# A change to a kernel

A Trainium2 kernel in Tile for eight cores. Each change is traced through the code before it is run; then its result is given, and at the end why.

## The inputs

From the reference program:

~~~python
D_MODEL = 4096
BATCH = 1
SEQ = 256
DEPTH = 1
MIX_WIDTH = D_MODEL
CONV_WIDTH = MIX_WIDTH // 2
ATTN_WIDTH = MIX_WIDTH - CONV_WIDTH
HEAD_DIM = 128
N_Q_HEADS = ATTN_WIDTH // HEAD_DIM
N_KV_HEADS = max(1, N_Q_HEADS // 4)
GQA_GROUP = N_Q_HEADS // N_KV_HEADS
KV_WIDTH = N_KV_HEADS * HEAD_DIM
WINDOW = 128
BLOCK = 128
DN_ALPHA = (2.0 * DEPTH) ** 0.25
DN_BETA = (8.0 * DEPTH) ** -0.25
LN_EPS = 1e-5
NEG_INF = -1e30
OFF_CB = 0
OFF_CC = OFF_CB + CONV_WIDTH
OFF_CH = OFF_CC + CONV_WIDTH
OFF_CZ = OFF_CH + CONV_WIDTH
OFF_Q = OFF_CZ + CONV_WIDTH
OFF_K = OFF_Q + ATTN_WIDTH
OFF_V = OFF_K + KV_WIDTH
OFF_AZ = OFF_V + KV_WIDTH
PROJ_WIDTH = OFF_AZ + ATTN_WIDTH
kernel_name = "hybrid_shortconv_swa_deepnorm_encoder"
_drawn_inputs = setup_float32
def setup_float32(seed: int = 0) -> dict:
    key = jax.random.key(0)
    ks = jax.random.split(key, 10)
    x = jax.random.normal(ks[0], (BATCH, SEQ, D_MODEL), jnp.float32)
    emb_ln_g = 1.0 + 0.02 * jax.random.normal(ks[1], (D_MODEL,), jnp.float32)
    emb_ln_b = 0.02 * jax.random.normal(ks[2], (D_MODEL,), jnp.float32)
    col_scale = (jnp.ones((PROJ_WIDTH,), jnp.float32)
                 .at[OFF_CH:OFF_CZ].set(DN_BETA)
                 .at[OFF_V:OFF_AZ].set(DN_BETA))
    w_in = (jax.random.normal(ks[3], (DEPTH, D_MODEL, PROJ_WIDTH), jnp.float32)
            * (D_MODEL ** -0.5) * col_scale)
    conv_w = jax.random.normal(ks[4], (DEPTH, 3, CONV_WIDTH), jnp.float32) * (3.0 ** -0.5)
    sink = 0.5 * jax.random.normal(ks[5], (DEPTH, N_Q_HEADS), jnp.float32)
    w_out = (jax.random.normal(ks[6], (DEPTH, MIX_WIDTH, D_MODEL), jnp.float32)
             * (MIX_WIDTH ** -0.5) * DN_BETA)
    ln_g = 1.0 + 0.02 * jax.random.normal(ks[7], (DEPTH, D_MODEL), jnp.float32)
    ln_b = 0.02 * jax.random.normal(ks[8], (DEPTH, D_MODEL), jnp.float32)
    return {"x": x, "emb_ln_g": emb_ln_g, "emb_ln_b": emb_ln_b, "w_in": w_in,
            "conv_w": conv_w, "sink": sink, "w_out": w_out, "ln_g": ln_g, "ln_b": ln_b}
def setup_float32(seed=0):
    import zlib
    import numpy as np
    out = dict(_drawn_inputs(seed))
    spreads = {}
    factors = {'emb_ln_g': 2.707, 'emb_ln_b': 2.752, 'sink': 64.0, 'ln_g': 7.968, 'ln_b': 7.991}
    for name, (base, spread) in spreads.items():
        noise = np.random.default_rng([zlib.crc32(name.encode()), seed]).standard_normal(out[name].shape)
        drawn = base * np.exp(spread * noise) if base else spread * noise
        out[name] = __import__('jax').numpy.asarray(drawn.astype(out[name].dtype))
    for name, factor in factors.items():
        out[name] = (out[name] * factor).astype(out[name].dtype)
    return out
def setup_inputs():
    return {k: jnp.asarray(v).astype(jnp.bfloat16) for k, v in setup_float32(0).items()}
~~~

## The kernel

This version passes the check below.

~~~python
import numpy as np
import concourse.bass as bass
import concourse.tile as tile
from concourse import masks, mybir
from concourse.libnrt import (
    PhysicalAddress,
    get_dma_mask_from_physical,
    logical_to_physical_core_id,
)
FP32 = mybir.dt.float32
BF16 = mybir.dt.bfloat16
ALU = mybir.AluOpType
ACTF = mybir.ActivationFunctionType
AX = mybir.AxisListType
D = 4096
KT = 32
OFF_CB, OFF_CC, OFF_CH, OFF_CZ = 0, 2048, 4096, 6144
OFF_Q, OFF_K, OFF_AZ = 8192, 10240, 11264
EPS = 1e-5
ALPHA = 2.0 ** 0.25
SCALE = 128 ** -0.5
GROUPS = [list(range(8))]
ALL = ("core_a", "core_b", "hbm")
def input_shard_spec():
    return {
        "sink": (None, ALL),
        "conv_w": (None, None, ALL),
        "ln_g": (None, ALL),
        "ln_b": (None, ALL),
        "w_out": (None, None, ALL),
    }
def kernel(tc, ins, outs):
    nc = tc.nc
    x, w_in, w_out = ins["x"], ins["w_in"], ins["w_out"]
    out = outs[0]
    slopes = np.exp2(-8.0 * np.arange(1, 17, dtype=np.float32) / 16).astype(np.float32)
    slope_t = nc.inline_tensor(slopes.reshape(8, 2), name="slopes_t")
    with tc.manual_schedule(), tc.sbuf_pool(name="big", bufs=1) as big, tc.sbuf_pool(
        name="wk", bufs=2
    ) as wk, tc.psum_pool(name="acc", bufs=6) as accp, tc.psum_pool(
        name="tp", bufs=2
    ) as tpp:
        xv = x[0].rearrange("(m p) c -> p m c", p=128)
        xc = big.tile([128, 2, 2, 512], BF16, name="xc", tag="xc")
        xs = big.tile([128, 2, 384], BF16, name="xs")
        def load_x(eng, c, a=0, b=512):
            eng.dma_start(out=xc[:, c, :, a:b], in_=xv[:, :, c * 512 + a : c * 512 + b])
        gbrow = big.tile([64, 128], BF16, name="gbrow")
        load_x(nc.sync, 0, 0, 256)
        load_x(nc.scalar, 0, 256, 512)
        load_x(nc.scalar, 1, 0, 256)
        load_x(nc.scalar, 1, 256, 512)
        nc.gpsimd.dma_start(out=gbrow[0:32, :], in_=ins["emb_ln_g"].rearrange("(k c) -> k c", k=32))
        nc.gpsimd.dma_start(out=gbrow[32:64, :], in_=ins["emb_ln_b"].rearrange("(k c) -> k c", k=32))
        warm = big.tile([128, 512], BF16, name="warm", tag="sb")
        nc.vector.memset(warm[:], 0.0)
        epst = big.tile([128, 1], FP32, name="epst")
        nc.vector.memset(epst[:], EPS)
        actw = big.tile([128, 1], FP32, name="actw")
        nc.scalar.activation(actw[:], epst[:], ACTF.Copy)
        ident = big.tile([128, 128], BF16, name="ident")
        masks.make_identity(nc, ident[:])
        hall = big.tile([128, KT, 258], BF16, name="hall")
        hc = hall[:, 0:8, :]
        hB = [hall[:, 8 + 8 * j : 16 + 8 * j, :] for j in range(3)]
        stx = big.tile([128, 8, 12], FP32, name="stx")
        kvr = big.tile([128, 258], FP32, name="kvr")
        kv2 = big.tile([128, 2, 256], BF16, name="kv2")
        coll_a = tc.collective(
            replica_groups=GROUPS, stream="kv", shared_outs=[*hB, stx[:], kvr[:], kv2[:]], sems=6
        )
        cc = coll_a.__enter__()
        def hT(l):
            return hall[:, l, :]
        def arms(engines=(mybir.EngineType.Pool,)):
            for arm in tc.SwitchCoreId(list(engines), n=128):
                base = arm.logical - arm.logical % 8
                phys = [logical_to_physical_core_id(base + i, arm.node_id_4) for i in range(8)]
                mask = [get_dma_mask_from_physical(p, phys[0]) for p in phys]
                yield arm, arm.logical % 8, phys, mask
        def gather(s, dst, src):
            inc = cc.remote_dma_broadcast_einops(dst, src, remote_sem=s, repeat="R p f -> S p R f")
            cc.wait_inc(s, inc, acquire=[dst])
        def gather_pair(s, pairs):
            inc = 0
            for dst, src in pairs:
                inc += cc.remote_dma_broadcast_einops(dst, src, remote_sem=s, repeat="R p f -> S p R f")
            cc.wait_inc(s, inc, acquire=[dst for dst, _ in pairs])
        def after(later, earlier, why):
            tc.add_manual_dep(
                later.ins,
                earlier.ins.name,
                mybir.DependencyInfo(mybir.DependencyClass.Sync, mybir.DependencyReason.DATA),
                reason=why,
            )
        pid = nc.partition_id()
        qcol = pid * 256
        half = (pid // 2) % 2
        kvcol = (pid % 2) * 512 + (pid // 4) * 256
        wv = w_in[0].rearrange("(kt p) c -> p kt c", p=128)
        wslab = w_in[0][1024:4096, :].rearrange("(r j p) c -> p j r c", r=8, j=3)
        def load_w(dst, off, n, k0, k1):
            if k0 < 8:
                src = wv[:, k0:k1, bass.ds(off, n)]
            else:
                j, r0 = divmod(k0 - 8, 8)
                src = wslab[:, j, r0 : r0 + k1 - k0, bass.ds(off, n)]
            return nc.sync.dma_start(out=dst[:, k0:k1, :], in_=src)
        wq = big.tile([128, KT, 256], BF16, name="wq", tag="wq")
        wkv = big.tile([128, 16, 256], BF16, name="wkv", tag="wkv")
        waz = big.tile([128, KT, 256], BF16, name="waz", tag="waz")
        wconv = [big.tile([128, KT, 256], BF16, name=f"wc{i}") for i in range(4)]
        sink_sb = big.tile([128, 2], BF16, name="sink_sb")
        slope_sb = big.tile([128, 2], FP32, name="slope_sb")
        for c in range(2):
            load_w(wq, OFF_Q + qcol, 256, 2 * c, 2 * c + 2)
            load_w(waz, OFF_AZ + qcol, 256, 2 * c, 2 * c + 2)
            if c == 0:
                nc.sync.dma_start(out=xs[:], in_=xv[:, :, bass.ds(pid * 384 + 1024, 384)])
            early = load_w(wconv[0], OFF_CC + qcol, 256, 2 * c, 2 * c + 2)
        landed = []
        def load_group(c):
            first = None
            for w, off in ((wq, OFF_Q), (waz, OFF_AZ), (wconv[0], OFF_CC)):
                step = 2 if (c, w) == (1, wconv[0]) or (c % 2 == 0 and w is wq) else 4
                for k in range(4 * c, 4 * c + 4, step):
                    if (c, k) == (1, 6):
                        break
                    d = load_w(w, off + qcol, 256, k, k + step)
                    first = first or d
                landed.append(d)
            return first
        load_group(1)
        woA = big.tile([128, 16, 512], BF16, name="woA", tag="wq")
        woC = big.tile([128, 16, 512], BF16, name="woC", tag="waz")
        wov = w_out[0].rearrange("(kt p) c -> p kt c", p=128)
        mhalf = big.tile([128, 2], FP32, name="mhalf")
        nc.vector.memset(mhalf[:], -0.5)
        psg = accp.tile([128, 1024], BF16, name="acc")
        pslab = accp.tile([128, 1024], BF16, name="acc")
        pt1 = accp.tile([128, 1024], BF16, name="acc")
        acc = [accp.tile([128, 512], FP32, name="acc") for _ in range(6)]
        acc[4], acc[5] = acc[5], acc[4]
        def warm_mm(n, c=512):
            for i in range(n):
                nc.tensor.matmul(acc[0][:, 0:c], warm[:, 0:128], warm[:, 0:c], start=True, stop=True)
        warm_mm(5)
        warm_mm(1, 256)
        gT = big.tile([128, KT], FP32, name="gT")
        cen = big.tile([128, 2], FP32, name="cen")
        stats = big.tile([128, 2, 10, 6], FP32, name="stats")
        spare = stats[:].rearrange("p m a f -> p m (a f)")
        for m in range(2):
            nc.vector.tensor_scalar(
                spare[:, m, 0:32], xc[:, 0, m, 0:32], 1.0 / 32, None, op0=ALU.mult, op1=ALU.add, accum_out=cen[:, m : m + 1]
            )
        def center(t, ms=range(2)):
            for m in ms:
                nc.vector.tensor_scalar(t[:, m, :], t[:, m, :], cen[:, m : m + 1], None, op0=ALU.subtract)
        def transp(h, between=None):
            c = h // 2
            kts = (2 * h, 2 * h + 1)
            if h == 1:
                ps = [pt1[:, k * 256 : 256 + k * 256] for k in range(2)]
            else:
                ps = [tpp.tile([128, 1024], BF16, name="tp")[:, 0:256] for k in range(2)]
            for k in range(2):
                o = (h % 2) * 256 + k * 128
                for m in range(2):
                    nc.tensor.transpose(ps[k][:, m * 128 : (m + 1) * 128], xc[:, c, m, o : o + 128], ident[:])
            if between is not None:
                between()
            for k, kt in enumerate(kts):
                if kt in (1, 7):
                    nc.vector.tensor_scalar(hc[:, kt, 0:256], ps[k], gT[:, kt : kt + 1], None, op0=ALU.mult)
                else:
                    nc.scalar.activation(hc[:, kt, 0:256], ps[k], ACTF.Copy, scale=gT[:, kt : kt + 1])
        wtiles = [w[:, :, j * 128 : (j + 1) * 128] for w in (wq, waz, wconv[0]) for j in range(2)]
        def mm1(tiles, k0, k1):
            for i in tiles:
                for k in range(k0, k1):
                    nc.tensor.matmul(
                        acc[i][:, 0:258], wtiles[i][:, k, :], hT(k), start=(k == 0), stop=(k == KT - 1)
                    )
        mv = big.tile([128, 2, 2], FP32, name="mv")
        srow = big.tile([128, 2, 2], FP32, name="srow")
        rstd = srow[:, 1, :]
        sb = big.tile([128, 2, 256], FP32, name="sb", tag="sb")
        gaz = big.tile([128, 2, 256], FP32, name="gaz")
        strow = big.tile([128, 512], FP32, name="strow", tag="xown")
        def stat_rows():
            nc.vector.tensor_copy(stats[:, :, 2:10, :], stx[:].rearrange("p r (m f) -> p m r f", m=2))
            for m in range(2):
                nc.vector.bn_aggr(mv[:, m, :], stats[:, m])
            veps = big.tile([128, 2], FP32, name="veps")
            nc.vector.tensor_scalar(veps[:], mv[:, :, 1], EPS, None, op0=ALU.add)
            nc.gpsimd.tensor_tensor(rstd, veps[:], mhalf[:], op=ALU.pow)
            nc.vector.tensor_scalar(srow[:, 0, :], mv[:, :, 0], -1.0, None, op0=ALU.mult)
            nc.gpsimd.dma_start(
                out=strow[0:1].rearrange("o (p c) -> o p c", c=4),
                in_=srow[:].rearrange("p a m -> p (a m)"),
            )
            nc.gpsimd.partition_broadcast(gaz[:].rearrange("p a t -> p (a t)"), strow[0:1])
            nc.scalar.activation(
                sb[:].rearrange("q a (m p) -> q a m p", m=2),
                gaz[:].rearrange("q j t -> q (j t)").rearrange("q (p a m) -> q a m p", a=2, m=2),
                ACTF.Copy,
            )
        gb_sb = big.tile([128, 2, KT], BF16, name="gb_sb")
        gTs = big.tile([128, 3], FP32, name="gTs")
        hS = big.tile([128, 3, 258], BF16, name="hS")
        stS = big.tile([128, 12], FP32, name="stS")
        oo = [[big.tile([128, 8, 256], BF16, name=f"o{m}{a}") for a in range(2)] for m in range(2)]
        uu = [big.tile([128, 258], FP32, name=f"uu{j}") for j in range(2)]
        for t in uu:
            nc.gpsimd.memset(t[:], 0.0)
        negd = big.tile([128, 512], FP32, name="negd", tag="negd")
        msk = big.tile([128, 512], FP32, name="msk", tag="msk")
        nc.gpsimd.iota(
            negd[:].rearrange("p (m k) -> p m k", m=2),
            pattern=[[128, 2], [-1, 256]],
            base=0,
            channel_multiplier=1,
            allow_small_or_imprecise_dtypes=True,
        )
        nc.gpsimd.tensor_scalar(msk[:], negd[:], 0.0, None, op0=ALU.min)
        gbS = big.tile([128, 3, 2], BF16, name="gbS")
        center(xc[:, 0, :, 0:256])
        center(xc[:, 0, :, 256:512])
        nc.tensor.transpose(psg[:, 0:32], gbrow[0:32, :], ident[0:32, 0:32])
        nc.scalar.activation(gT[:], psg[:, 0:32], ACTF.Copy)
        def spread_gb():
            nc.tensor.transpose(pslab[:, 0:64], gbrow[:], ident[0:64, 0:64])
            center(xc[:, 1, :, 0:256], (0,))
            gb = pslab[:, 0:64].rearrange("p (w k) -> p w k", w=2)
            nc.vector.tensor_copy(hc[:, :, 256:258], gb[:, :, 0:8].rearrange("p w k -> p k w"))
            nc.vector.tensor_copy(gb_sb[:], gb)
        transp(0, spread_gb)
        transp(1)
        center(xc[:, 1, :, 0:256], (1,))
        nc.vector.tensor_copy(gbS[:], gb_sb[:, :, bass.ds(pid * 3 + 8, 3)].rearrange("p w k -> p k w"))
        nc.vector.tensor_copy(gTs[:], gbS[:, :, 0])
        center(xc[:, 1, :, 256:512])
        center(xs[:])
        mm1((0, 1), 0, 2)
        transp(2)
        mm1((2, 3), 0, 2)
        for j in range(3):
            for m in range(2):
                nc.tensor.transpose(
                    pslab[:, j * 256 + m * 128 : j * 256 + (m + 1) * 128],
                    xs[:, m, j * 128 : (j + 1) * 128],
                    ident[:],
                )
        mm1((4,), 0, 2)
        def share(j, d):
            t = nc.vector.tensor_copy(hS[:, j, 256:258], gbS[:, j, :])
            after(t, d, "the weights that are due first load first")
            gather(cc.sems[1 + j], hB[j], hS[:, j, :])
            return t
        def evac_slab(j):
            nc.vector.tensor_scalar(
                hS[:, j, 0:256], pslab[:, j * 256 : (j + 1) * 256], gTs[:, j : j + 1], None, op0=ALU.mult
            )
        evac_slab(0)
        shared = share(0, early)
        evac_slab(1)
        evac_slab(2)
        transp(3)
        mm1((0, 1, 2, 3, 4), 2, 4)
        mm1((5,), 0, 4)
        for m in range(2):
            nc.vector.bn_stats(stS[:, m * 6 : (m + 1) * 6], xs[:, m, :])
        nc.gpsimd.tensor_scalar(negd[:], negd[:], 0.0, None, op0=ALU.max)
        nc.gpsimd.tensor_tensor(negd[:], msk[:], negd[:], op=ALU.subtract)
        for c in range(2, 8):
            if c == 4:
                shared = share(1, landed[3])
                gather(cc.sems[4], stx[:], stS[:])
                for i in range(2):
                    for m in range(2):
                        nc.vector.bn_stats(stats[:, m, i, :], xc[:, i, m, :])
            if c == 6:
                nc.gpsimd.tensor_scalar(msk[:], negd[:], -128.0, -1e32, op0=ALU.is_lt, op1=ALU.mult)
                nc.gpsimd.tensor_tensor(negd[:], negd[:], msk[:], op=ALU.add)
                shared = share(2, landed[9])
                stat_rows()
                for a in range(2):
                    nc.vector.memset(oo[1][a][:, 1:8, :], 0.0)
            if c == 2:
                first = load_w(wconv[0], OFF_CC + qcol, 256, 6, 8)
                load_group(c)
            else:
                first = load_group(c)
            if c % 2 == 0:
                after(first, shared, "a slab goes ahead of the weights it meets")
            if c == 6:
                nc.sync.dma_start(out=sink_sb[:], in_=ins["sink"][:, :].broadcast_to([128, 2]))
                nc.sync.dma_start(out=slope_sb[:], in_=slope_t[bass.ds(pid, 1), :].broadcast_to([128, 2]))
                erow = big.tile([128, 2, 512], BF16, name="erow", tag="msk")
                bc = {}
                for i, nm in enumerate(("emb_ln_g", "emb_ln_b")):
                    nc.sync.dma_start(
                        out=erow[0:1, i, :],
                        in_=ins[nm].rearrange("(o c) -> o c", o=1)[:, bass.ds(pid * 512, 512)],
                    )
                    bc[nm] = big.tile([128, 512], BF16, name="bc_" + nm)
                    nc.gpsimd.partition_broadcast(bc[nm][:], erow[0:1, i, :])
        for c in range(4):
            if c == 0:
                src = wv[:, 0:8, :].rearrange("p (i b) c -> p i b c", b=2)
            else:
                src = wslab[:, c - 1].rearrange("p (i b) c -> p i b c", b=2)
            nc.sync.dma_start(
                out=wkv[:, 4 * c : 4 * c + 4, :],
                in_=src[:, :, bass.ds(half, 1), bass.ds(OFF_K + kvcol, 256)].rearrange("p i b c -> p (i b) c"),
            )
        chain = []
        def shallow(d, n=4):
            if len(chain) >= n:
                after(d, chain[-n], "a shallow queue lets the exchanges through")
            chain.append(d)
        def load_conv(i, k0, k1, n=4):
            off = (OFF_CC, OFF_CH, OFF_CB, OFF_CZ)[i]
            for k in range(k0, k1, n):
                shallow(load_w(wconv[i], off + qcol, 256, k, k + n))
        load_conv(1, 0, 32)
        cwb = big.tile([128, 2, 3], BF16, name="cwb")
        for j in range(2):
            nc.sync.dma_start(
                out=cwb[:, j, :],
                in_=ins["conv_w"][0][:, j * 128 : (j + 1) * 128].rearrange("t p -> p t"),
                allow_slow_non_contiguous=True,
            )
        load_conv(2, 0, 32)
        xown = big.tile([128, 2, 512], BF16, name="xown", tag="xown")
        for m in range(2):
            nc.sync.dma_start(out=xown[:, m, :], in_=xv[:, m, bass.ds(pid * 512, 512)])
        load_conv(3, 0, 32)
        for c in range(1, 8):
            for i in range(0, 6, 2):
                if (c, i) in ((1, 4), (2, 0), (4, 0), (6, 0)):
                    mm1((i, i + 1), 4 * c, 4 * c + 2)
                    mm1((i, i + 1), 4 * c + 2, 4 * c + 4)
                else:
                    mm1((i, i + 1), 4 * c, 4 * c + 4)
        sinkf = big.tile([128, 2], FP32, name="sinkf")
        nc.gpsimd.tensor_scalar(sinkf[:], sink_sb[:], 1.0, None, op0=ALU.mult)
        bias_sb = big.tile([128, 2, 512], FP32, name="bias_sb")
        for j in range(2):
            nc.scalar.activation(bias_sb[:, j, :], negd[:], ACTF.Copy, scale=slope_sb[:, j : j + 1])
        pe_half = (nc.tensor.partition_id() // 2) % 2
        kv_acc = [tpp.tile([128, 512], FP32, name="tp") for _ in range(2)]
        for a in range(2):
            for k in range(16):
                nc.tensor.matmul(
                    kv_acc[a][:, 0:258],
                    wkv[:, k, a * 128 : (a + 1) * 128],
                    hall[:, bass.ds(pe_half + 2 * k, 1), :].rearrange("p o t -> p (o t)"),
                    start=(k == 0),
                    stop=(k == 15),
                )
        def evac(ps, tag):
            gb = wk.tile([128, 2], FP32, name="gb", bufs=4)
            nc.scalar.activation(gb[:], ps[:, 256:258], ACTF.Copy)
            u = wk.tile([128, 256], FP32, name="u", bufs=2)
            nc.vector.scalar_tensor_tensor(
                u[:], sb[:, 0, :], gb[:, 0:1], ps[:, 0:256], op0=ALU.mult, op1=ALU.add
            )
            r = wk.tile([128, 256], FP32, name="r", bufs=3)
            nc.vector.tensor_tensor(r[:], u[:], sb[:, 1, :], op=ALU.mult)
            return r, gb[:, 1:2]
        qT = big.tile([128, 2, 256], BF16, name="qT")
        for j in range(2):
            r, b = evac(acc[j], "q")
            nc.scalar.activation(qT[:, j, :], r[:], ACTF.Identity, bias=b)
        def silu_gate(r, b, dst):
            th = wk.tile([128, 256], FP32, name="th", bufs=1)
            z = wk.tile([128, 256], FP32, name="zz", bufs=1)
            nc.scalar.activation(z[:], r[:], ACTF.Identity, bias=b)
            nc.scalar.activation(th[:], z[:], ACTF.Tanh, scale=0.5)
            nc.vector.scalar_tensor_tensor(dst, th[:], 1.0, z[:], op0=ALU.add, op1=ALU.mult)
        def az_tile(j):
            r, b = evac(acc[2 + j], "az")
            silu_gate(r, b, gaz[:, j, :])
        az_tile(0)
        late = big.tile([128, 2048], FP32, name="late", tag="wkv")
        kvp = late[:, 0:516].rearrange("p (a f) -> p a f", a=2)
        kvs = late[:, 516:774]
        hres = late[:, 774:1798].rearrange("p (m f) -> p m f", m=2)
        for a in range(2):
            nc.scalar.activation(kvp[:, a, :], kv_acc[a][:, 0:258], ACTF.Copy)
        for arm, r_, phys, mask in arms():
            peer = r_ ^ 2
            to = PhysicalAddress.from_phys(phys[peer], node_id=arm.node_id_4)
            mk = get_dma_mask_from_physical(phys[r_], phys[peer])
            cc.remote_dma(
                kvr[:],
                kvp[:, 1 - (r_ // 2) % 2, :],
                remote_sem=cc.sems[5],
                pid=to.pnc,
                routing_id=to.rid,
                dma_engine_mask=mk,
            )
            inc = bin(get_dma_mask_from_physical(phys[peer], phys[r_])).count("1")
            cc.wait_inc(cc.sems[5], inc, acquire=[kvr[:]])
        cvc = [None, None]
        hh = [None, None]
        def cc_tile(j, a):
            r, b = evac(a, "cc")
            t = wk.tile([128, 256], FP32, name="cc_sb")
            nc.scalar.activation(t[:], r[:], ACTF.Identity, bias=b)
            cvc[j] = t
        az_tile(1)
        cc_tile(0, acc[4])
        nc.vector.tensor_tensor(
            kvs, kvp[:, bass.ds(half, 1), :].rearrange("p o f -> p (o f)"), kvr[:], op=ALU.add
        )
        r, b = evac(kvs, "kv")
        nc.vector.tensor_scalar(
            kv2[:, bass.ds(pid % 2, 1), :].rearrange("p o f -> p (o f)"), r[:], b, None, op0=ALU.add
        )
        for arm, r_, phys, mask in arms():
            peer = r_ ^ 1
            to = PhysicalAddress.from_phys(phys[peer], node_id=arm.node_id_4)
            mk = get_dma_mask_from_physical(phys[r_], phys[peer])
            cc.remote_dma(
                kv2[:, r_ % 2, :],
                kv2[:, r_ % 2, :],
                remote_sem=cc.sems[0],
                pid=to.pnc,
                routing_id=to.rid,
                dma_engine_mask=mk,
            )
            inc = bin(get_dma_mask_from_physical(phys[peer], phys[r_])).count("1")
            cc.wait_inc(cc.sems[0], inc, acquire=[kv2[:]])
        coll_a.__exit__(None, None, None)
        y_all = big.tile([128, 4, 8, 256], BF16, name="y_all")
        st_all = [big.tile([128, 8, 2, 6], FP32, name=f"st_all{m}") for m in range(2)]
        coll_b = tc.collective(
            replica_groups=GROUPS,
            shared_outs=[y_all[:], st_all[0][:], st_all[1][:], *[t[:] for p in oo for t in p]],
            sems=8,
        )
        cc = coll_b.__enter__()
        cwf = big.tile([128, 2, 3], FP32, name="cwf")
        nc.vector.tensor_copy(cwf[:], cwb[:])
        for k in range(0, 16, 2):
            shallow(nc.sync.dma_start(out=woA[:, k : k + 2, :], in_=wov[:, 16 + k : 18 + k, :]))
        def conv_mm(i, j, k0=0, k1=KT, a=None):
            if a is None:
                a = accp.tile([128, 512], FP32, name="acc")
            for k in range(k0, k1):
                nc.tensor.matmul(
                    a[:, 0:258],
                    wconv[i][:, k, j * 128 : (j + 1) * 128],
                    hT(k),
                    start=(k == 0),
                    stop=(k == KT - 1),
                )
            return a
        def load_woC(k, n=2):
            return nc.sync.dma_start(out=woC[:, k : k + n, :], in_=wov[:, k : k + n, :])
        for k in range(0, 12, 2):
            shallow(load_woC(k), 6 if k >= 10 else 4)
        cc_tile(1, acc[5])
        kT, vT = kv2[:, 0, :], kv2[:, 1, :]
        mean = big.tile([128, 2], FP32, name="mean")
        nc.gpsimd.tensor_tensor(mean[:], mv[:, :, 0], cen[:], op=ALU.add)
        rsa = big.tile([128, 2], FP32, name="rsa")
        nc.gpsimd.tensor_scalar(rsa[:], rstd, ALPHA, None, op0=ALU.mult)
        ab = big.tile([128, 512], FP32, name="ab", tag="negd")
        nc.gpsimd.tensor_scalar(ab[:], bc["emb_ln_b"][:], ALPHA, None, op0=ALU.mult)
        for m in range(2):
            nc.gpsimd.tensor_scalar(
                hres[:, m, :], xown[:, m, :], mean[:, m : m + 1], rsa[:, m : m + 1], op0=ALU.subtract, op1=ALU.mult
            )
            nc.gpsimd.tensor_tensor(hres[:, m, :], hres[:, m, :], bc["emb_ln_g"][:], op=ALU.mult)
            nc.gpsimd.tensor_tensor(hres[:, m, :], hres[:, m, :], ab[:], op=ALU.add)
        hlo = big.tile([128, 2, 72], BF16, name="hlo")
        nc.gpsimd.tensor_copy(hlo[:, 0, :], hres[:, 1, 440:512])
        nc.gpsimd.tensor_tensor(hlo[:, 1, :], hres[:, 1, 440:512], hlo[:, 0, :], op=ALU.subtract)
        def ch_gate(j, a):
            r, b = evac(a, "ch")
            nc.vector.scalar_tensor_tensor(uu[j][:, 1:257], r[:], b, cvc[j][:], op0=ALU.add, op1=ALU.mult)
        def ch_taps(j):
            ut = uu[j]
            cv = wk.tile([128, 256], FP32, name="cv")
            nc.vector.tensor_scalar(cv[:], ut[:, 0:256], cwf[:, j, 0:1], None, op0=ALU.mult)
            nc.vector.scalar_tensor_tensor(cv[:], ut[:, 1:257], cwf[:, j, 1:2], cv[:], op0=ALU.mult, op1=ALU.add)
            nc.vector.scalar_tensor_tensor(cv[:], ut[:, 2:258], cwf[:, j, 2:3], cv[:], op0=ALU.mult, op1=ALU.add)
            cvc[j] = cv
        def cb_tile(j, a):
            r, b = evac(a, "cb")
            h = wk.tile([128, 256], FP32, name="hcb")
            nc.vector.scalar_tensor_tensor(h[:], r[:], b, cvc[j][:], op0=ALU.add, op1=ALU.mult)
            hh[j] = h
        ch0 = conv_mm(1, 0)
        ch1 = conv_mm(1, 1)
        ch_gate(0, ch0)
        cb0 = conv_mm(2, 0, 0, 8)
        vtok = big.tile([128, 2, 128], BF16, name="vtok")
        psb = accp.tile([128, 1024], BF16, name="acc")
        for kblk in range(2):
            nc.tensor.transpose(
                psb[:, kblk * 128 : (kblk + 1) * 128], vT[:, kblk * 128 : (kblk + 1) * 128], ident[:]
            )
        nc.scalar.activation(vtok[:].rearrange("p a d -> p (a d)"), psb[:, 0:256], ACTF.Copy)
        s_sb = bias_sb[:].rearrange("p j (m k) -> p j m k", m=2)
        for j in range(2):
            ps = tpp.tile([128, 512], FP32, name="tp")
            for m in range(2):
                nc.tensor.matmul(
                    ps[:, m * 256 : (m + 1) * 256],
                    qT[:, j, m * 128 : (m + 1) * 128],
                    kT,
                    start=True,
                    stop=True,
                )
            nc.vector.scalar_tensor_tensor(
                bias_sb[:, j, :], ps[:], SCALE, bias_sb[:, j, :], op0=ALU.mult, op1=ALU.add
            )
        mx = big.tile([128, 2, 2], FP32, name="mx")
        for j in range(2):
            nc.vector.tensor_reduce(mx[:, j, :], s_sb[:, j], axis=AX.X, op=ALU.max)
        nm = big.tile([128, 2, 2], FP32, name="nm")
        esum = big.tile([128, 2, 2], FP32, name="esum")
        esink = big.tile([128, 2, 2], FP32, name="esink")
        pbf = big.tile([128, 2, 2, 256], BF16, name="pbf")
        for j in range(2):
            nc.vector.tensor_scalar(
                nm[:, j, :], mx[:, j, :], sinkf[:, j : j + 1], -1.0, op0=ALU.max, op1=ALU.mult
            )
        ch_gate(1, ch1)
        for j in range(2):
            nc.scalar.activation(esink[:, j, :], nm[:, j, :], ACTF.Exp, bias=sinkf[:, j : j + 1])
            for m in range(2):
                nc.scalar.activation(
                    pbf[:, j, m, :],
                    s_sb[:, j, m, :],
                    ACTF.Exp,
                    bias=nm[:, j, m : m + 1],
                    accum_out=esum[:, j, m : m + 1],
                )
        den = big.tile([128, 2, 2], FP32, name="den")
        nc.vector.tensor_tensor(den[:], esum[:], esink[:], op=ALU.add)
        rden = big.tile([128, 2, 2], FP32, name="rden")
        nc.vector.reciprocal(rden[:], den[:])
        for j in range(2):
            for m in range(2):
                nc.vector.tensor_scalar(
                    pbf[:, j, m, :], pbf[:, j, m, :], rden[:, j, m : m + 1], 0.5, op0=ALU.mult, op1=ALU.mult
                )
        ch_taps(0)
        ch_taps(1)
        cb_tile(0, conv_mm(2, 0, 8, KT, cb0))
        cb1 = conv_mm(2, 1)
        pT = big.tile([128, 2, 2, 256], BF16, name="pT", tag="xc")
        for j in range(2):
            psb = tpp.tile([128, 1024], BF16, name="tp")
            for kblk in range(2):
                for m in range(2):
                    nc.tensor.transpose(
                        psb[:, kblk * 256 + m * 128 : kblk * 256 + (m + 1) * 128],
                        pbf[:, j, m, kblk * 128 : (kblk + 1) * 128],
                        ident[:],
                    )
            nc.scalar.activation(pT[:, j].rearrange("p a q -> p (a q)"), psb[:, 0:512], ACTF.Copy)
        cz0 = conv_mm(3, 0, 0, 12)
        yA = big.tile([128, 2, 256], BF16, name="yA")
        ps = tpp.tile([128, 512], FP32, name="tp")
        for j in range(2):
            for kblk in range(2):
                nc.tensor.matmul(
                    ps[:, j * 256 : (j + 1) * 256],
                    vtok[:, kblk, :],
                    pT[:, j, kblk, :],
                    start=(kblk == 0),
                    stop=(kblk == 1),
                )
        nc.vector.tensor_tensor(
            yA[:].rearrange("p j q -> p (j q)"), ps[:], gaz[:].rearrange("p j q -> p (j q)"), op=ALU.mult
        )
        gather_pair(cc.sems[0], [(y_all[:, j], yA[:, j, :]) for j in range(2)])
        cb_tile(1, cb1)
        for j in range(2):
            r, b = evac(conv_mm(3, 0, 12, KT, cz0) if j == 0 else conv_mm(3, 1), "cz")
            gz = wk.tile([128, 256], FP32, name="gz", bufs=1)
            silu_gate(r, b, gz[:])
            yC = wk.tile([128, 256], BF16, name="yC")
            last_y = nc.vector.scalar_tensor_tensor(yC[:], gz[:], 0.5, hh[j][:], op0=ALU.mult, op1=ALU.mult)
            gather(cc.sems[1 + j], y_all[:, 2 + j], yC[:])
        for k in range(12, 16):
            after(load_woC(k, 1), last_y, "the last exchange of y goes first")
        for nm, parts in (("ln_g", 1), ("ln_b", 2)):
            t = big.tile([128, 512], BF16, name="bc_" + nm)
            for i in range(parts):
                w = 512 // parts
                sl = slice(i * w, (i + 1) * w)
                d = nc.sync.dma_start(out=t[:, sl], in_=ins[nm][:, sl].broadcast_to([128, w]))
                after(d, last_y, "the last exchange of y goes first")
            bc[nm] = t
        sqd = big.tile([128, 1], FP32, name="sqd")
        nc.scalar.activation(sqd[:], epst[:], ACTF.Sqrt)
        ng = big.tile([128, 512], BF16, name="ng")
        nc.gpsimd.tensor_scalar(ng[:], bc["ln_g"][:], -1.0, None, op0=ALU.mult)
        zp = [[accp.tile([128, 512], FP32, name="acc") for _ in range(2)] for _ in range(2)]
        cut = ((0, 256, 512), (0, 440, 512))
        def mm3(m, a, ks, rs=range(8)):
            c0, c1 = cut[m][a : a + 2]
            for r_ in rs:
                for k in ks:
                    nc.tensor.matmul(
                        zp[m][a][:, 0 : c1 - c0],
                        y_all[:, k, r_, m * 128 : (m + 1) * 128],
                        (woA if k < 2 else woC)[:, (k % 2) + 2 * r_, c0:c1],
                        start=(k == 0 and r_ == 0 and (m, a) != (1, 1)),
                        stop=(k == 3 and r_ == 7),
                    )
        zz = [big.tile([128, 512], FP32, name=f"z{m}", tag=("xown", "negd")[m]) for m in range(2)]
        st = [big.tile([128, 2, 6], FP32, name=f"st{m}") for m in range(2)]
        def add_res(m, a):
            if (m, a) == (1, 1):
                return nc.vector.bn_stats(st[m][:, a, :], zp[1][1][:, 0:72])
            sl = slice(cut[m][a], cut[m][a + 1])
            nc.vector.tensor_tensor(zz[m][:, sl], zp[m][a][:, 0 : sl.stop - sl.start], hres[:, m, sl], op=ALU.add)
            return nc.vector.bn_stats(st[m][:, a, :], zz[m][:, sl])
        zg = [big.tile([128, 512], FP32, name=f"zg{m}", tag=("sb", "kvs")[m]) for m in range(2)]
        mvz = [big.tile([128, 2], FP32, name=f"mvz{m}") for m in range(2)]
        rz = [big.tile([128, 1], FP32, name=f"rz{m}") for m in range(2)]
        def share_stats(m):
            gather(
                cc.sems[3 + m],
                st_all[m][:].rearrange("p r a f -> p r (a f)"),
                st[m][:].rearrange("p a f -> p (a f)"),
            )
        def scale_g(m, a):
            sl = slice(cut[m][a], cut[m][a + 1])
            z = zp[1][1][:, 0:72] if (m, a) == (1, 1) else zz[m][:, sl]
            nc.vector.tensor_tensor(zg[m][:, sl], z, bc["ln_g"][:, sl], op=ALU.mult)
        def norm_stats(m):
            nc.vector.bn_aggr(mvz[m][:], st_all[m][:].rearrange("p r a f -> p (r a f)"))
            nc.scalar.activation(rz[m][:], mvz[m][:, 1:2], ACTF.Sqrt, bias=epst[:])
        om_t = big.tile([128, 2, 256], BF16, name="om", tag="msk")
        om = [om_t[:, a, :] for a in range(2)]
        def shift(eng, m, a):
            sl = slice(a * 256, (a + 1) * 256)
            eng.scalar_tensor_tensor(
                zg[m][:, sl], ng[:, sl], mvz[m][:, 0:1], zg[m][:, sl], op0=ALU.mult, op1=ALU.add
            )
        def norm(m):
            for a in range(2):
                sl = slice(a * 256, (a + 1) * 256)
                shift(nc.vector, m, a)
                if a == 0:
                    nc.vector.reciprocal(rz[m][:], rz[m][:])
                nc.vector.scalar_tensor_tensor(
                    om[a] if m == 0 else oo[1][a][:, 0, :], zg[m][:, sl], rz[m][:], bc["ln_b"][:, sl], op0=ALU.mult, op1=ALU.add
                )
        parts = ((0, 1, 4), (0, 4, 6), (0, 6, 8), (1, 1, 4), (1, 4, 6), (1, 6, 8))
        early_stores = [(0, a, r, r + 4) for a in range(2) for r in (0, 4)] + [(1, 0, 0, 1)]
        late_stores = [(1, a, r0, r1) for a, r0, r1 in parts]
        part_sems = (0, 1, 2, 3, 6, 7)
        def store(m, a, r0, r1, eng=nc.sync):
            dst = out[0, m * 128 : (m + 1) * 128, :].rearrange("p (r f) -> p r f", r=8)
            return eng.dma_start(out=dst[:, r0:r1, a * 256 : (a + 1) * 256], in_=oo[m][a][:, r0:r1])
        def send(m, engines, stores):
            for arm, r_, phys, mask in arms(engines):
                to = PhysicalAddress.from_phys(phys[0], node_id=arm.node_id_4)
                if r_ == 0:
                    store(1, 1, 0, 1, nc.gpsimd)
                for i, (a, r0, r1) in enumerate(parts):
                    if r_ == 0:
                        inc = sum(bin(mk).count("1") for mk in mask[r0:r1])
                        cc.wait_inc(cc.sems[part_sems[i]], inc, acquire=[oo[m][a][:, r0:r1, :]])
                    elif r0 <= r_ < r1:
                        cc.remote_dma(
                            oo[m][a][:, r_, :],
                            oo[m][a][:, 0, :],
                            remote_sem=cc.sems[part_sems[i]],
                            pid=to.pnc,
                            routing_id=to.rid,
                            dma_engine_mask=mask[r_],
                        )
                if r_ == 0:
                    stores()
        def mm3s(m, ks):
            for a in range(2):
                mm3(m, a, ks)
        mm3s(0, (0,))
        mm3s(0, (1,))
        for i in range(2):
            nc.tensor.matmul(zp[1][1][:, 0:72], ident[:], hlo[:, i, :], start=(i == 0), stop=False)
        mm3(1, 0, (0,))
        for k, a, r0, r1 in ((2, 0, 0, 6), (2, 1, 0, 6), (3, 0, 0, 6), (3, 1, 0, 4)):
            mm3(0, a, (k,), range(r0, r1))
        mm3(0, 0, (2, 3), range(6, 8))
        mm3(0, 1, (3,), range(4, 6))
        mm3(0, 1, (2, 3), range(6, 8))
        add_res(0, 0)
        add_res(0, 1)
        share_stats(0)
        scale_g(0, 0)
        scale_g(0, 1)
        for a in range(2):
            if a == 1:
                mm3(1, a, (0,))
            mm3(1, a, (1,))
            mm3(1, a, (2,))
            mm3(1, a, (3,))
        norm_stats(0)
        norm(0)
        gather_pair(cc.sems[5], [(oo[0][a][:], om[a]) for a in range(2)])
        add_res(1, 0)
        last = add_res(1, 1)
        share_stats(1)
        scale_g(1, 0)
        scale_g(1, 1)
        norm_stats(1)
        norm(1)
        for t in (om_t[0:1, 0, 0:1], om_t[0:1, 1, 0:1], st[0][0:1, 0, 0:1], st[1][0:1, 0, 0:1]):
            nc.gpsimd.memset(t, 0.0)
        send(
            1,
            (mybir.EngineType.Pool, mybir.EngineType.SP),
            lambda: [
                after(store(*t), last, "the statistics go out first") for t in early_stores + late_stores
            ],
        )
        coll_b.__exit__(None, None, None)
~~~

## The check

Each version is built for the chip and then run in the instruction-level simulator with its race detector on. The run must end, and the outputs must be finite and agree with the reference within bounds. A version can fail by a data race, a semaphore race, a deadlock, NaN or inf, wrong values, a read of memory that it has not written, or a refusal by the build. The simulator fills memory that was never written with NaN and refuses most reads of bytes that still belong to an earlier tile. Tile gives a tile its slot at its first write; tiles of one tag take their slots in the order in which the code first writes them, while other ready work may be reordered; a deadlock over slots is found when the kernel is built.

## Change 1, to the kernel above

~~~diff
--- before.py
+++ after.py
@@ -669,9 +669,15 @@
                 to = PhysicalAddress.from_phys(phys[0], node_id=arm.node_id_4)
                 if r_ == 0:
                     store(1, 1, 0, 1, nc.gpsimd)
+                else:
+                    cc.remote_sem_update(
+                        cc.sems[part_sems[-1]], pid=to.pnc, routing_id=to.rid, dma_engine_mask=mask[r_]
+                    )
                 for i, (a, r0, r1) in enumerate(parts):
                     if r_ == 0:
                         inc = sum(bin(mk).count("1") for mk in mask[r0:r1])
+                        if i == len(parts) - 1:
+                            inc += sum(bin(mk).count("1") for mk in mask[1:])
                         cc.wait_inc(cc.sems[part_sems[i]], inc, acquire=[oo[m][a][:, r0:r1, :]])
                     elif r0 <= r_ < r1:
                         cc.remote_dma(
~~~

### Trace

1. The diff has two hunks of effect, both inside `send`.
 - An `else:` for `r_ != 0` adds `cc.remote_sem_update(cc.sems[part_sems[-1]], ...)` ahead of the parts loop. It touches semaphore index 7 on `phys[0]` and no tile.
 - For `r_ == 0` and `i == 5`, `inc` grows by the popcounts of `mask[1:]`. No buffer, bank, tag or shape changes.

2. Which semaphore is it? `part_sems = (0, 1, 2, 3, 6, 7)`, so `part_sems[-1]` is 7, and `coll_b` declares `sems=8`. The index is in range. Other users of index 7 in `coll_b`: the y gathers use 0, 1 and 2, the statistics use `cc.sems[3 + m]` (3 and 4), and `om` uses 5. Only part 5, `(1, 6, 8)`, uses 7, so no earlier wait in `coll_b` shares it.

3. Count what arrives. Let n_r be the popcount of `mask[r]`.
 - Core 1 takes the `else`, adds n_1 to index 7, then sends parts 0 and 3 on indices 0 and 6's predecessor in the tuple, 2.
 - That last index needs correction: `part_sems[3]` is 3. Core 1 therefore sends data on 0 and 3.
 - Core 4 adds n_4 to 7, then sends on `part_sems[1]` = 1 and `part_sems[4]` = 6.
 - Core 7 adds n_7 to 7, then sends part 2 on index 2 and part 5 on index 7, adding n_7 again.

 Index 7 receives n_1 to n_7 from the updates and n_6 + n_7 from data. The other five indices keep their totals.

4. Count what is awaited. At `i == 5`, `inc = sum(... mask[6:8])` is n_6 + n_7, and `mask[1:]` adds n_1 to n_7. The two sums agree. With eight full masks of 16 that would be 32 + 112 = 144. The guard `i == len(parts) - 1` is 5 and `parts` has six entries, so it fires once.

5. Do both ends use the same mask? `mask = [get_dma_mask_from_physical(p, phys[0]) for p in phys]` is built in every arm from that arm's `phys`, and the sender passes `mask[r_]`. The counts agree if an update posts one increment per engine in its mask. The body of `remote_sem_update` is left out. The Trainium skill's DMA page says each participating engine's last descriptor posts +1, which supports counting per engine but does not describe this call.

6. Can early updates satisfy the wait before data lands? The same DMA page warns that increments of two transfers sharing a semaphore can fill a count early. Here the threshold equals everything that can ever reach index 7. If n_6 of core 6's data were missing, the value would be at most total minus n_6. The wait for `oo[1][1][:, 6:8, :]` cannot pass on updates alone, in any arrival order. The sharing does not mask a missing slab.

7. Can an update arrive before core 0 has readied index 7? It has no source tile, so the dependency on `norm(1)` that holds back `remote_dma` does not hold it. It does follow, in each arm, the Pool memsets of `om_t` and `st[1]`, whose slots are read by the sends of `gather_pair(cc.sems[5], ...)` and `share_stats(1)`. Further, `om` is computed from `norm_stats(0)`, which reads `st_all[0]`, acquired by a wait for all eight cores' statistics, core 0's included. Core 0 must already be inside `coll_b` to send them. Nothing on core 0 waits on or clears index 7 between there and part 5, so an early increment only accumulates.

8. Could the new call hang? A sender waits for nothing that core 0 does in this block. Core 0 waits for parts 0 to 4 at unchanged totals, then part 5; all seven non-zero cores execute the `else` unconditionally. Core 0 sends itself no update, and `mask[1:]` excludes `mask[0]`. Nothing is left over at `coll_b.__exit__`.

9. Legality: `pid=to.pnc`, `routing_id=to.rid` and `dma_engine_mask=mask[r_]` match the keywords of the neighbouring `cc.remote_dma`. The Trainium skill's hang page names remote semaphore updates as remote writes and warns of them beside crossbar transposes. No DMA here asks for `transpose=True`; the transposes are TensorE's. No SBUF, PSUM or DRAM access is added, so stores and values stay as they were.

10. Weighing: the riskiest addition is the shared index 7, closed by `inc += sum(bin(mk).count("1") for mk in mask[1:])`, which makes the threshold the full total. The remaining uncertainty is the unseen per-engine increment and builder acceptance of the update; a different increment would hang or leave a count. The printed lines forecast a pass.

Verdict before the run: it passes the check (chance of passing: 76 in 100).

### Result

The version passed the check.

## Why change 1 passed

A near version failed with a semaphore race:

~~~text
concourse.bass_interp.WorkerRaceCondition: Worker process crashed during simulation: 1 (exit code 1)
Worker 1 raised bass_rust.SemaphoreRace: core 2 (I-1764) increments semaphore 102:collective_1_88 from 32 to 48 and is ordered neither after DVE (I-7009)'s wait for it >= 32 nor after core 2 (I-1642) (incremented it to 18), core 7 (I-1642) (incremented it to 20), core 0 (I-1642) (incremented it to 22), core 4 (I-1642) (incremented it to 24), core 3 (I-1642) (incremented it to 26), core 1 (I-1642) (incremented it to 28), core 6 (I-1642) (incremented it to 30), core 5 (I-1642) (incremented it to 32), which that wait counted: on hardware it may land first and be what that wait saw instead.
~~~

From that version to this one:

~~~diff
--- before.py
+++ after.py
@@ -671,11 +671,12 @@
                     store(1, 1, 0, 1, nc.gpsimd)
                 else:
-                    i = next(i for i, (a, r0, r1) in enumerate(parts) if a == 1 and r0 <= r_ < r1)
                     cc.remote_sem_update(
-                        cc.sems[part_sems[i]], pid=to.pnc, routing_id=to.rid, dma_engine_mask=mask[r_]
+                        cc.sems[part_sems[-1]], pid=to.pnc, routing_id=to.rid, dma_engine_mask=mask[r_]
                     )
                 for i, (a, r0, r1) in enumerate(parts):
                     if r_ == 0:
-                        inc = (1 + a) * sum(bin(mk).count("1") for mk in mask[r0:r1])
+                        inc = sum(bin(mk).count("1") for mk in mask[r0:r1])
+                        if i == len(parts) - 1:
+                            inc += sum(bin(mk).count("1") for mk in mask[1:])
                         cc.wait_inc(cc.sems[part_sems[i]], inc, acquire=[oo[m][a][:, r0:r1, :]])
                     elif r0 <= r_ < r1:
~~~

The rule comes from the message: a remote increment that an earlier wait on the same semaphore did not count is a race when it is ordered neither after that wait nor after the increments that the wait counted, since it may then be what that wait saw. `remote_sem_update` has no tile operand, so `norm(1)` does not hold it back as it holds back the data sends.

In the near version, core 2 satisfies `a == 1 and r0 <= r_ < r1` at part 3, so its update goes to `part_sems[3]` = 3. `share_stats(0)` uses the same index, `cc.sems[3 + m]` with m = 0. The message names a DVE wait for 32 and a rise of 16 from core 2, from 32 to 48. The DVE reader is `bn_aggr` on `st_all[0]` in `norm_stats(0)`: here `wait_inc` itself only declares the count, this DVE reader of its `acquire=` buffer does the waiting on DVE, and DVE touches no other buffer acquired on index 3 afterwards. The eight increments in the message that the wait counted are of 2 each, up to 32: the gather adds 16 to a count that already stood at 16.

The passing kernel's data on index 3 is protected. Its source needs every core's `share_stats(1)`, which reads `st[1]`, and DVE writes that after `norm_stats(0)`. Core 2 having received the statistics of core 0 does not show that core 0 has finished its own wait, nor that every increment which that wait counts has landed there.

The new version sends every update to `cc.sems[part_sems[-1]]`, index 7, which has no earlier wait in `coll_b`. Its one announced total, n_6 + n_7 plus n_1 to n_7, is all that arrives, so no order of arrival meets it early.

On a chip. No chip run of this version is shown, and a pass in the simulator leaves that open.

The trace in hindsight. Step 2 decided it: no other user of index 7. Steps 4 and 6 closed the count; 32 + 112 = 144 recounts for masks of 16, and core 2's rise of 16 in the message fits its share.

Step 1's "two hunks" is one printed hunk with two edits. Step 3's "6's predecessor in the tuple, 2" is false, and the step itself corrects it to 3. Step 8's "Core 0 waits for parts 0 to 4" is loose: `wait_inc` executes nothing here, and the later stores wait.

Step 5 guessed the increment per engine and step 10 builder acceptance; the pass settles both for the simulator. Step 7's order after the memsets rests on an unprinted issuing engine; the pass shows no race there.

To carry over. When a remote signal without a tile operand is added to a semaphore, list every earlier wait on that index in the collective: the signal must be ordered after that wait or after the increments it counted, and receiving data that a peer did not send behind that wait shows neither that the peer has passed its own wait nor that those increments have landed there. Where the index has a single wait, check that its total equals everything that can arrive, apart from increments ordered after that wait or after the increments it counted.
